# A change to a kernel

A Trainium2 kernel in raw Bass. Each change is traced through the code before it is run; then its result is given, and at the end why.

## The inputs

From the reference program:

~~~python
D_MODEL = 1024
BATCH = 1
SEQ = 512
DEPTH = 1
N_META = 16
ATT_HEADS = 4
ATT_HEAD_DIM = 64
ATT_V_DIM = 2 * ATT_HEAD_DIM
REC_HEADS = 4
REC_DK = 128
REC_DV = 128
ATT_WIDTH = ATT_HEADS * ATT_V_DIM
REC_WIDTH = REC_HEADS * REC_DV
MIX_WIDTH = ATT_WIDTH + REC_WIDTH
COL_SIZES = (
    ATT_HEADS * 2 * ATT_HEAD_DIM,
    ATT_HEADS * 2 * ATT_HEAD_DIM,
    ATT_WIDTH,
    REC_HEADS * REC_DK,
    REC_HEADS * REC_DK,
    REC_WIDTH,
    REC_WIDTH,
)
IN_COLS = sum(COL_SIZES)
SPLIT_POINTS = tuple(int(v) for v in np.cumsum(COL_SIZES)[:-1])
Q_BLOCK = 128
REC_CHUNK = 64
ROPE_THETA = 10000.0
PEER_HEADS = 8
PEER_QUERY_DIM = 256
N_KEYS = 128
N_EXPERTS = N_KEYS * N_KEYS
PEER_TOPK = 16
PEER_BLOCK = 128
EPS = 1e-6
DEPTH_2 = 4
N_MIXERS = 3
EXPAND = 2
D_INNER = EXPAND * D_MODEL
POOL_WINDOWS = (2, 4, 8, 16)
N_POOL_GROUPS = len(POOL_WINDOWS)
POOL_GROUP = D_INNER // N_POOL_GROUPS
CONV_WIDTH = 3
N_HEADS = 16
QK_NOPE_DIM = 128
QK_ROPE_DIM = 64
Q_LORA_RANK = 384
def setup_inputs(seed=0):
    out = dict(first_inputs(seed))
    for name, value in second_inputs(seed + 1).items():
        if name != "x":
            out[name + "_2"] = value
    return out
def setup_inputs(seed=0):
    import zlib
    import numpy as np
    out = dict(_drawn_inputs(seed))
    spreads = {}
    factors = {'diff_lambda_k2': 4.173,
     'pool_norm_2': 2.777,
     'pool_scale_2': 3.941,
     'conv_norm_2': 2.79,
     'mla_norm_2': 8.0,
     'mla_q_norm_2': 8.0,
     'mla_kv_norm_2': 8.0,
     'final_norm_2': 2.795}
    for name, (base, spread) in spreads.items():
        noise = np.random.default_rng([zlib.crc32(name.encode()), seed]).standard_normal(out[name].shape)
        drawn = base * np.exp(spread * noise) if base else spread * noise
        out[name] = __import__('jax').numpy.asarray(drawn.astype(out[name].dtype))
    for name, factor in factors.items():
        out[name] = (out[name] * factor).astype(out[name].dtype)
    return out
~~~

## The kernel

This version passes the check below. Parts that the changes do not touch are left out, as marked.

~~~python
import math
from contextlib import ExitStack
import numpy as np
import concourse.bass as bass
from concourse import mybir
F32 = mybir.dt.float32
F32R = mybir.dt.float32r
I32 = mybir.dt.int32
U32 = mybir.dt.uint32
ALU = mybir.AluOpType
ACT = mybir.ActivationFunctionType
AX_X = mybir.AxisListType.X
P = 128
D = 1024
KD = D // P
T = 512
TT = T // P
M = 16
TM = T + M
# ... lines 20 to 29 left out
KI = DI // P
WINDOWS = (2, 4, 8, 16)
MLA_HEADS = 16
QL, KL = 3, 2
MLA_SCALE = (128 + 64) ** -0.5
COLUMNS = 53200
STAGE = 64
AHEAD = 11
PER_STAGE = 10
TAIL = KEYS - AHEAD * TT - PER_STAGE * 8
RING = 4
# ... lines 41 to 47 stand in the diff
    for name, n in parts:
        out[name] = at
        at += n
    return out, at
SLAB_AT, N_FIRST = _starts(_FIRST, 0)
# ... lines 53 to 56 left out
BY_VECTOR = ("pin0", "pgrp0", "pout0", "cin", "cout", "pin1", "pgrp1", "pout1")
# ... lines 58 to 65 left out
            counts[slab] = n[who]
            if who:
                vector.add(slab)
    return counts, vector
LOW_N, VECTOR_SLABS = _low_counts()
# ... lines 71 to 77 stand in the diff
    for name, n in _FIRST + _SECOND:
        s0, t0 = SLAB_AT[name], TILE_AT[name]
        for i in range(n):
            if name == "av":
                t = i if i < 3 else 4
# ... lines 83 to 86 left out
            elif name.startswith(("wo", "wq")) or name in ("ak", "aq", "rf", "rq", "rg", "cin", "mz", "mlat") or name.startswith("pin"):
                t = i
            elif name in ("cout", "mout") or name.startswith("pout"):
# ... lines 90 to 92 left out
            elif name == "mqr":
                t = (8 * i + 7) // 3
            elif name == "mhead":
# ... lines 96 to 104 left out
NORMS = (("mix", 8), ("att", HEADS), ("rec", HEADS), ("ffn", 8), ("fin1", 8), ("pool0", 8), ("conv", 8), ("mla", 8), ("qlat", 3), ("kvlat", 2), ("pool1", 8), ("fin2", 8))
NORM_I = {name: i for i, (name, _) in enumerate(NORMS)}
NORM_K = dict(NORMS)
NORM_AT, _ = _starts(NORMS, 0)
STREAMED = ("ffn", "fin1", "conv", "mla", "pool1", "fin2")
SPLIT_AT, _ = _starts([(name, n) for name, n in NORMS if name in ("mix", "ffn", "pool0", "conv", "mla", "qlat", "kvlat", "pool1")], 0)
# ... lines 111 to 122 left out
class Steps:
# ... lines 124 to 129 left out
    def wait(self, n=None):
        self.eng.wait_ge(self.sem, at(self.n if n is None else n, self.i, self.per))
# ... lines 132 to 137 left out
def build(nc, a):
    with ExitStack() as ctx:
        psA = ctx.enter_context(nc.psum_tensor("ring_banks", [P, 4, 512], F32))
        psB = ctx.enter_context(nc.psum_tensor("work_banks", [P, 4, 512], F32))
# ... lines 142 to 157 left out
        hT = region("hT", KD, T)
        xn = region("xn", KD, T)
# ... lines 160 to 165 left out
        sq = region("sq", 2, TM)
        ms = region("ms", TM)
        rt = region("rt", TM)
# ... lines 169 to 177 left out
        def pcol(name, i=0, n=1):
            c = PAR_AT[name] + i
            return par[:, c:c + n]
# ... lines 181 to 280 left out
        mz = region("mz", KI, T)
        mz_lo = rounded("mz_lo", "mz", KI, T)
        lat = region("lat", QL + KL + 1, T)
        lat_hi = rounded("lat_hi", "lat", QL + KL, T)
        latn = region("latn", QL + KL, T)
# ... lines 286 to 311 left out
        xsc = sem("normed_scaled")
        xhi = sem("normed_hi_ready")
# ... lines 314 to 322 left out
        out_ = sem("tile_taken")
        sqr = sem("square_ready")
        squ = sem("square_summed")
        tot = sem("streamed_squares_summed")
        msr = sem("mean_square_ready")
        rtr = sem("root_ready")
        xnr = sem("normed_ready")
# ... lines 330 to 398 left out
        s_out = sem("output_written")
# ... lines 400 to 413 left out
        def _(sp):
            def load_slab(src, s, j, i=None):
                if s >= RING:
                    step = 0 if i is None else FREED[s] - FREED[s - RING]
                    sp.wait_ge(done, at(FREED[s - RING], i, step))
                piece = src[j] if i is None else src[bass.ds(i * RING + j, 1)].rearrange("o p n -> p (o n)")
                sp.dma_start(slot[s % RING], piece.rearrange("p (k m) -> p k m", k=8)).then_inc(loaded[s % RING], 16)
# ... lines 421 to 440 left out
            sp.dma_start(hT, a["xT"]).then_inc(s_in, 16)
            sp.dma_start(hM, a["metaT"]).then_inc(s_in, 16)
            sp.dma_start(const, a["const"]).then_inc(s_in, 16)
            sp.dma_start(par, a["par"]).then_inc(s_in, 16)
            layer("ak", 4)
            sp.dma_start(cosA, a["cosA"]).then_inc(s_tab, 16)
            sp.dma_start(sinA, a["sinA"]).then_inc(s_tab, 16)
            for name, n in _FIRST[1:]:
                layer(name, n)
                if name == "rf":
                    sp.wait_ge(xm_l, 1)
                    sp.dma_start(reset, a["reset"]).then_inc(s_tab3, 16)
                if name == "rq":
                    sp.wait_ge(s_rope, 2 * HEADS)
                    sp.dma_start(lgm, a["levels"]).then_inc(s_tab3, 16)
            for s in range(U_AT, U_AT + RING):
                load_slab(a["u"], s, s - U_AT)
            def next_u(u, i=None):
                s = U_AT + RING + u
                if u < KEYS - RING:
                    sp.wait_ge(done, at(FREED[s - RING], i, 4))
                    piece = a["u"][s - U_AT] if i is None else a["u"][bass.ds(i * 4 + (s - U_AT), 1)].rearrange("o p n -> (o p) n")
                    sp.dma_start(slot[s % RING], piece.rearrange("p (k m) -> p k m", k=8)).then_inc(loaded[s % RING], 16)
                sp.wait_ge(out_, at(TILE_AT["hid"] + u + 1, i, 4))
                dst = a["early"][u] if i is None else a["early"][bass.ds(i * 4 + u, 1)].rearrange("o p t -> (o p) t")
                sp.dma_start(dst, early[u % 4]).then_inc(p_hw[u % 4], 16)
# ... lines 467 to 469 left out
            for t in range(T // STAGE):
                for r in range(PER_STAGE):
                    next_u(AHEAD * TT + PER_STAGE * t + r)
                if t == 0:
                    sp.wait_ge(p_tc, TT)
                    sp.dma_start(vbuf[0], a["v"][0].rearrange("p (j d) -> p j d", j=4)).then_inc(p_v[0], 16)
                sp.wait_ge(p_st, STAGE // 4 * (t + 1))
# ... lines 477 to 479 left out
            def group(g, b, gi):
                vsrc = a["v"][g] if gi is None else a["v"][bass.ds(gi * 2 + g, 1)].rearrange("o p n -> (o p) n")
                gsrc = a["gates"][g] if gi is None else a["gates"][bass.ds(gi * 2 + g, 1)].rearrange("o i t n -> (o i) t n")
                if gi is not None:
                    sp.wait_ge(p_y, gi * 2 + (g - 1))
                sp.dma_start(gbuf[:, b].rearrange("p t r n -> p t (r n)"), gsrc).then_inc(p_g[b], 16)
                esrc = a["early"][4 * g:4 * g + 4] if gi is None else a["early"][bass.ds(gi * 8 + 4 * g, 4)]
                sp.dma_start(ge[:, b], esrc.rearrange("r p t -> p r t")).then_inc(p_hl[b], 16)
                if g:
                    sp.dma_start(vbuf[b], vsrc.rearrange("p (j d) -> p j d", j=4)).then_inc(p_v[b], 16)
            for b in range(2):
                sp.wait_ge(p_gw[b], T // STAGE // 2 * 2 * 16)
# ... lines 492 to 495 left out
            for b in range(4):
                sp.wait_ge(p_hw[b], KEYS // 4 * 16)
            with sp.Fori(0, 15) as i:
# ... lines 499 to 502 left out
            sp.wait_ge(xnr, NORM_AT["pool0"])
            sp.dma_start(rcnt, a["counts"]).then_inc(s_tab2, 16)
            for name, n in _SECOND:
                layer(name, n, first=name != "pin0")
                if name == "cout":
                    sp.wait_ge(done, TILE_AT["cout"] + 8)
                    sp.dma_start(posi.bitcast(I32), a["positions"]).then_inc(s_tab2, 16)
# ... lines 510 to 518 stand in the diff
            pool.wait_ge(s_ones, 1)
            def split_slab(s, i=None):
                pool.wait_ge(whr, at(slab_n(s), i, RING))
                w_hi, w_lo = slab(s)
                pool.tensor_tensor(w_lo, slot[s % RING], w_hi.bitcast(F32), ALU.subtract).then_inc(split, 1)
            def split_slabs(s0, n):
                with pool.Fori(0, n // RING) as i:
                    for r in range(RING):
                        split_slab(s0 + r, i)
                for s in range(s0 + n // RING * RING, s0 + n):
                    split_slab(s)
# ... lines 530 to 534 left out
            split_slabs(0, SLAB_AT["ri"])
            pool.wait_ge(s_rope, 2 * HEADS)
            pool.memset(pairT, 0.0).then_inc(g_z, 1)
            split_slabs(SLAB_AT["ri"], SLAB_AT["wo"] - SLAB_AT["ri"])
            pool.wait_ge(g_x, 1)
            pool.tensor_tensor(kd, kd, kk, ALU.mult).then_inc(g_q, 1)
            pool.wait_ge(g_x, 3)
            pool.tensor_tensor(qd, qd, q_rec, ALU.mult).then_inc(g_q, 1)
            split_slabs(SLAB_AT["wo"], SLAB_AT["sk"] - SLAB_AT["wo"])
            split_slabs(U_AT, KEYS)
# ... lines 545 to 551 stand in the diff
                n, k0, kn = NORM_I[name], NORM_AT[name], NORM_K[name]
                if n:
                    pe.wait_ge(msr, n)
                if name in STREAMED:
                    pe.wait_ge(squ, k0 + kn)
                    pe.matmul(psB[:, 3, :], ones, newt[:, 0:T], start=True, stop=True).then_inc(tot, 1)
                    return
                for k in range(kn):
                    pe.wait_ge(sqr, k0 + k + 1)
                    if meta:
                        pe.matmul(psB[:, 2, 0:M], ones, sq[:, (k0 + k) % 2, T:TM], start=(k == 0), stop=(k == kn - 1))
                    pe.matmul(psB[:, 3, :], ones, sq[:, (k0 + k) % 2, 0:T],
                              start=(k == 0), stop=(k == kn - 1)).then_inc(squ, 1)
            def norm_heads(name, keys=False):
                pe.wait_ge(msr, NORM_I[name])
                for h in range(HEADS):
                    k = NORM_AT[name] + h
                    if keys and h == HEADS - 1:
                        pe.wait_ge(g_k, HEADS)
                    pe.wait_ge(sqr, k + 1)
                    pe.matmul(psB[:, h, :], ones, sq[:, k % 2, 0:T], start=True, stop=True).then_inc(squ, 1)
            def free_bank(t, i=None, per=0):
                if t >= RING:
                    pe.wait_ge(out_, at(t - RING + 1, i, per))
                return psA[:, t % RING, :]
            def project8(name, n, x=(xh, xlo), meta=False, between=None, fresh=None):
                s0, t0 = SLAB_AT[name], TILE_AT[name]
                def tiles(r0, count, i, first=0):
                    for r in range(r0, r0 + count):
                        slab_in(pe, s0 + first + r, i)
                        free_bank(t0 + first + r, i, 4)
                    for k in range(8):
                        if fresh and count == 2:
                            pe.wait_ge(fresh[0], fresh[1] + k + 1)
                        for r in range(r0, r0 + count):
                            w = pick(slab(s0 + r), k)
                            if meta and k == 7:
                                pe.wait_ge(xm_l, 1)
                                for km in range(8):
                                    product(pe, psB[:, r, 0:M], pick(slab(s0 + r), km), pick((xmh, xmlo), km), km == 0, km == 7)
                            mm = product(pe, psA[:, (t0 + r) % RING, :], w, pick(x, k, slice(0, T)), k == 0, k == 7)
                            if k == 7:
                                mm.then_inc(done, 1)
                    if between:
# ... lines 596 to 604 stand in the diff
                            tiles(r, 1, i, first)
            def project16(name, x, ready, base=0):
                s0, t0 = SLAB_AT[name], TILE_AT[name]
                with pe.Fori(0, 2) as i:
                    for r in range(4):
                        bank = free_bank(t0 + r, i, 4)
                        for half in range(2):
                            if r == 0:
                                pe.wait_ge(ready, base + 8 * half + 8)
# ... lines 614 to 618 left out
            def tokens_first(name, meta_bank, between):
                s0, t0 = SLAB_AT[name], TILE_AT[name]
                for r in range(4):
                    between(r)
# ... lines 623 to 638 left out
            def rotate(j):
                pe.wait_ge(out_, j + 1)
# ... lines 641 to 644 left out
            def rotate_some(r):
                if r == 1:
                    pe.wait_ge(out_, TILE_AT["rf"] + 4)
# ... lines 648 to 656 left out
            pe.wait_ge(out_, TILE_AT["av"] + TT + 1)
            def filler(name, r):
                s0, t = SLAB_AT[name], TILE_AT[name] + r
                pe.wait_ge(out_, t)
# ... lines 661 to 750 left out
            pe.wait_ge(msr, NORM_I["att"] + 1)
# ... lines 752 to 759 left out
            pe.wait_ge(out_, TILE_AT["rg"] + 4)
# ... lines 761 to 792 left out
            pe.wait_ge(out_, TILE_AT["wq"] + 16)
# ... lines 794 to 855 left out
            pe.wait_ge(out_, TILE_AT["hid"] + KEYS)
            spread(0, None, first=True)
            spread(1, None)
            with pe.Fori(0, 14) as i:
# ... lines 860 to 863 left out
            pe.wait_ge(p_ya, KD)
            norm("fin1")
            def pool_layer(j):
                norm(f"pool{j}")
                project8(f"pin{j}", 32, fresh=(xnr, NORM_AT[f"pool{j}"]))
# ... lines 869 to 871 left out
                with pe.Fori(0, 2) as i:
                    for r in range(4):
                        slab_in(pe, s0 + r, i)
                        for half in range(2):
                            t = 2 * r + half
                            bank = free_bank(t0 + t, i, 8)
                            for k in range(4):
                                x = tuple(v[:, bass.ds(i * 8 + (t // 4 * 4 + k), 1), :].rearrange("p o n -> p (o n)")
                                          for v in (pooledh, pooled))
                                mm = product(pe, bank, pick(slab(s0 + r), 4 * half + k), x, k == 0, k == 3)
                            mm.then_inc(done, 1)
                project16(f"pout{j}", (xx, zb_lo), z_h, 16 * j)
            pool_layer(0)
            norm("conv")
# ... lines 886 to 901 stand in the diff
            s0, t0 = SLAB_AT["mqr"], TILE_AT["mqr"]
            def rotate_queries(t):
                pe.wait_ge(out_, t0 + t + 1)
                pe.wait_ge(s_rope, 2 * HEADS + max(t, 1))
                pe.matmul(psB[:, (t + 1) % 2, :], rot, qrope[:, t, :], start=True, stop=True).then_inc(s_perm, 1)
            for t in range(8):
                bank = free_bank(t0 + t)
                for k in range(QL):
# ... lines 910 to 912 left out
                    mm = product(pe, bank, pick(slab(s0 + w // 8), w % 8), pick((lat_hi, lat_lo), k), k == 0, k == QL - 1)
# ... lines 914 to 917 left out
            def head_tile(x, h, i):
                s = SLAB_AT["mhead"] + h
                t = TILE_AT["mhead"] + (x if h == 0 else 4 * h - 1 + x)
                w, ln = slab(s), (lat_hi, lat_lo)
                bank = free_bank(t, i, 16)
                if x == 0:
                    slab_in(pe, s, i)
                    for k in range(QL):
                        mm = product(pe, bank, pick(w, k), pick(ln, k), k == 0, k == QL - 1)
                elif x == 1:
                    for k in range(KL):
# ... lines 929 to 935 left out
            def mla_scores(c, i):
                h, n = divmod(c, TT)
                e, keys = h % 2, (n + 1) * P
                if n == 0:
                    pe.wait_ge(out_, at(TILE_AT["mhead"] + (2 if h == 0 else 4 * h + 1), i, 16))
# ... lines 941 to 955 left out
            def mla_weigh(c, i):
# ... lines 957 to 960 left out
                if n == 0:
                    free_bank(t, i, 16)
                    pe.wait_ge(out_, at(TILE_AT["mhead"] + (3 if h == 0 else 4 * h + 2), i, 16))
# ... lines 964 to 993 left out
        def _(act):
            def slab_high(s, i=None, per=RING):
                act.wait_ge(loaded[s % RING], at(16 * (s // RING + 1), i, 16 * per // RING))
                act.activation(whi[s % RING], slot[s % RING], ACT.Copy).then_inc(whr, 1)
            def norm(name, src, meta=None, ready=None, during=(), behind=()):
                n, k0, kn = NORM_I[name], NORM_AT[name], NORM_K[name]
                for k in range(kn):
                    if k0 + k >= 2:
                        act.wait_ge(squ, k0 + k - 1)
                    if ready:
                        act.wait_ge(ready[0], ready[1] + k + 1)
                    if meta:
                        act.activation(sq[:, (k0 + k) % 2, T:TM], meta(k), ACT.Square)
                    act.activation(sq[:, (k0 + k) % 2, 0:T], src(k), ACT.Square).then_inc(sqr, 1)
                    for s in during[k] if during else ():
                        slab_high(s)
                act.wait_ge(msr, n + 1)
                w = TM if meta else T
                act.activation(rt[:, 0:w], ms[:, 0:w], ACT.Abs_reciprocal_sqrt).then_inc(rtr, 1)
                for k in range(kn if name in SPLIT_AT else 0):
                    act.wait_ge(xsc, SPLIT_AT[name] + k + 1)
                    full, rounded_ = ((latn[:, k, :], lat_hi[:, k, :]) if name == "qlat" else
                                  (latn[:, QL + k, :], lat_hi[:, QL + k, :]) if name == "kvlat" else
                                  (xn[:, k, :], xh[:, k, :]))
                    act.activation(rounded_, full, ACT.Copy).then_inc(xhi, 1)
                if meta:
                    act.wait_ge(xm_s, 1)
                    act.activation(xmh, xm[:, 0:KD, :], ACT.Copy).then_inc(xm_h, 1)
                for s in behind:
                    slab_high(s)
            def squares(name, first, heads=range(HEADS)):
                for h in heads:
                    k = NORM_AT[name] + h
                    act.wait_ge(squ, k - 1)
                    act.activation(sq[:, k % 2, 0:T], mixed[:, first + h, :], ACT.Square).then_inc(sqr, 1)
            def root(name):
                act.wait_ge(msr, NORM_I[name] + 1)
                act.activation(head_root, head_ms, ACT.Abs_reciprocal_sqrt).then_inc(rtr, 1)
            def take(dst, t, i=None, per=0, func=ACT.Copy, rows=P, bank=None):
                act.wait_ge(done, at(t + 1, i, per))
                act.activation(dst, psA[0:rows, t % RING if bank is None else bank, :], func).then_inc(out_, 1)
# ... lines 1035 to 1058 left out
            for t in range(TT):
                act.activation(av[:, t, :], psA[:, (TILE_AT["av"] + t) % RING, :], ACT.Copy).then_inc(out_, 1)
            act.activation(av[0:M, TT, :], psB[0:M, 3, :], ACT.Copy).then_inc(out_, 1)
# ... lines 1062 to 1080 left out
            for n in range(HEADS * TT):
# ... lines 1082 to 1088 left out
                act.activation(wT[0:M, TT, :], meta_turned(i), ACT.Copy).then_inc(a_c, 1)
# ... lines 1090 to 1095 left out
                if i == TT - 1:
                    act.wait_ge(a_o, n + 1)
                    act.activation(mixed[:, h, :], psA[:, 3, :], ACT.Copy).then_inc(a_oc, 1)
# ... lines 1099 to 1107 left out
                if n == 3:
                    act.wait_ge(out_, TILE_AT["rq"] + 4)
                    act.activation(q_rec, q_rec, ACT.Silu).then_inc(g_qs, 1)
# ... lines 1111 to 1117 left out
            def take_keys(h):
                act.wait_ge(g_t, h + 1)
                act.activation(kdT[:, h, 0:TT, :], psA[:, 1 + h % 2, :].rearrange("p (a b) -> p a b", b=P), ACT.Copy)
                act.activation(kdT[0:M, h, TT, :], meta_keys(h), ACT.Copy).then_inc(g_k, 1)
# ... lines 1122 to 1131 left out
            act.wait_ge(out_, TILE_AT["rg"] + 4)
            act.activation(gate, gate, ACT.Silu).then_inc(g_gs, 1)
            for h in range(HEADS):
                act.wait_ge(g_o, h + 1)
                act.activation(mixed[:, HEADS + h, :], psA[:, h, :], ACT.Copy).then_inc(g_oc, 1)
# ... lines 1137 to 1140 left out
            norm("ffn", lambda k: hT[:, k, :], ready=(out_, TILE_AT["wo"]),
                 during=[(wo + 4 + k,) for k in range(6)] + [(), ()], behind=(wq + 2, wq + 3))
# ... lines 1143 to 1183 left out
            def stages(t0, i):
                for t in (t0, t0 + 1):
                    if t >= 2:
                        act.wait_ge(p_gw[t % 2], at(32 * (t // 2), i, 32))
                    for c in range(STAGE // 4):
                        q = c % 4
                        act.wait_ge(p_om, at(STAGE // 4 * t + c + 1, i, STAGE // 2))
                        act.activation(stage[t % 2].rearrange("p g r t -> p (g r) t")[:, :, 4 * c:4 * c + 4]
                                       .rearrange("p j t -> p t j"),
                                       psB[:, q, :].rearrange("p (t j) -> p t j", j=P), ACT.Copy).then_inc(p_st, 1)
# ... lines 1194 to 1198 left out
            def split_v_hi(b, gi):
                act.wait_ge(p_v[b], at(16, gi, 16))
                for r in range(4):
                    act.activation(vhi[b][:, r, :], vbuf[b][:, r, :], ACT.Copy).then_inc(p_vh, 1)
# ... lines 1203 to 1205 left out
            with act.Fori(0, 16) as i:
                for b in range(2):
                    split_v_hi(b, i)
            for r in range(RING):
                slab_high(SLAB_AT["pin0"] + r)
            norm("fin1", lambda k: hT[:, k, :], ready=(p_ya, 0))
            def pairs(s0):
                return [(s0 + 2 * k + 4, s0 + 2 * k + 5) for k in range(7)] + [()]
            def pool_layer(j):
                s0 = SLAB_AT[f"pin{j}"]
                norm(f"pool{j}", lambda k: hT[:, k, :], ready=(out_, TILE_AT["mout"]) if j else (xnr, NORM_AT["fin1"]),
                     during=pairs(s0 - 16) if j else (), behind=(s0 + 2, s0 + 3) if j else ())
                t0 = TILE_AT[f"pin{j}"]
                act.wait_ge(u_a, j + 1)
                def turn(m0, i):
                    for c in range(2):
                        if m0 or i is not None:
                            act.wait_ge(u_p, at(16 * j + m0 + c - 1, i, 2))
                        take(upad[:, c, M:TM], t0 + 2 * (m0 + c), i, 4)
                        slab_high(s0 + 2 * (m0 + c) + 4, i)
                        m = m0 + c if i is None else None
                        z = zb[:, m, :] if i is None else zb[:, bass.ds(i * 2 + m0 + c, 1), :].rearrange("p o n -> p (o n)")
                        take(z, t0 + 2 * (m0 + c) + 1, i, 4, func=ACT.Silu)
                        slab_high(s0 + 2 * (m0 + c) + 5, i)
                turn(0, None)
                with act.Fori(0, 7) as i:
                    turn(2, i)
# ... lines 1233 to 1239 stand in the diff
                if m:
                    act.wait_ge(c_y, at(m, i, 1))
                for x in range(4):
                    take(cbuf[:, x, :], TILE_AT["cin"] + 4 * m + x, i, 4, func=ACT.Silu if x == 3 else ACT.Copy)
                    slab_high(cin + 4 * m + x + 4, i)
# ... lines 1245 to 1269 stand in the diff
                    slab_high(head0 + t // 2 - 1)
            slab_high(head0 + 3)
            act.wait_ge(s_rope, 2 * HEADS + 9)
            def take_head(x, h, i):
                t = TILE_AT["mhead"] + (x if h == 0 else 4 * h - 1 + x)
                e = h % 2
                if x == 0:
                    rows = slice(64 * e, 64 * e + 64)
                    pair = (qrope[rows, h // 2, :] if i is None else
                            qrope[rows, bass.ds(i * 2 + h // 2, 1), :].rearrange("p o n -> p (o n)"))
                    act.activation(qrh[rows, e, :], pair, ACT.Copy)
                take((qh[:, e, :], kh[:, e, :], vh[:, e].rearrange("p a b -> p (a b)"))[x], t, i, 16)
# ... lines 1282 to 1288 left out
            def mla_head(h, i):
                for n in range(TT):
# ... lines 1291 to 1296 left out
                    act.activation(mpT[:, c % 2, 0:n + 1, :],
                                   psB[:, 2 + c % 2, 0:(n + 1) * P].rearrange("p (a b) -> p a b", b=P), ACT.Copy).then_inc(m_c, 1)
# ... lines 1299 to 1319 left out
            norm("fin2", lambda k: hT[:, k, :], ready=(out_, TILE_AT["pout1"]),
                 during=pairs(SLAB_AT["pout1"])[:6] + [(), ()])
        @block.vector
        def _(dve):
# ... lines 1324 to 1328 left out
            def norm(name, src, dst, g, meta=False, width=D, during=(), behind=()):
                n, k0, kn = NORM_I[name], NORM_AT[name], NORM_K[name]
                if name in STREAMED:
                    dve.wait_ge(tot, STREAMED.index(name) + 1)
                else:
                    dve.wait_ge(squ, k0 + kn)
                w = T
                if meta:
                    w = TM
                    dve.tensor_scalar(ms[:, T:TM], psB[:, 2, 0:M], 1.0 / width, EPS, ALU.mult, ALU.add)
                dve.tensor_scalar(ms[:, 0:T], psB[:, 3, :], 1.0 / width, EPS, ALU.mult, ALU.add).then_inc(msr, 1)
                for s in during:
                    slab_low(s)
                dve.wait_ge(rtr, n + 1)
                if n:
                    dve.wait_ge(xnr, k0)
                step(dve.scalar_tensor_tensor(newt[:, 0:w], rt[:, 0:w], -0.5, rt[:, 0:w], ALU.mult, ALU.mult))
                step.wait()
                step(dve.tensor_tensor(newt[:, 0:w], newt[:, 0:w], ms[:, 0:w], ALU.mult))
                step.wait()
                step(dve.scalar_tensor_tensor(rstd[:, 0:w], newt[:, 0:w], 1.5, rt[:, 0:w], ALU.add, ALU.mult))
                step.wait()
                wide = name in SPLIT_AT
                def lo(k):
                    dve.wait_ge(xhi, SPLIT_AT[name] + k + 1)
                    full, low, high = (v[:, k, :] if name == "qlat" else v[:, QL + k, :] if name == "kvlat" else v[:, k, :]
                                       for v in ((latn, lat_lo, lat_hi) if name.endswith("lat") else (xn, xlo, xh)))
                    dve.tensor_tensor(low, full, high.bitcast(F32), ALU.subtract).then_inc(xnr, 1)
                for k in range(kn):
                    dve.scalar_tensor_tensor(dst(k), src(k), g(k), rstd[:, 0:T], ALU.mult, ALU.mult).then_inc(xsc if wide else xnr, 1)
                    if wide and k:
                        lo(k - 1)
                if wide:
                    lo(kn - 1)
                if meta:
                    for k in range(kn):
                        ins = dve.scalar_tensor_tensor(xm[:, k, :], hM[:, k, :], g(k), rstd[:, T:TM], ALU.mult, ALU.mult)
                    ins.then_inc(xm_s, 1)
                    dve.wait_ge(xm_h, 1)
                    dve.wait_ge(xm_s, 1)
                    dve.tensor_tensor(xmlo, xm[:, 0:KD, :], xmh.bitcast(F32), ALU.subtract).then_inc(xm_l, 1)
                for s in behind:
                    slab_low(s)
            def norm_heads(name, first, g):
                mean, root, r = head_ms, head_root, head_rstd
                k0 = NORM_AT[name]
                dve.wait_ge(squ, k0 + HEADS)
                dve.tensor_scalar(mean, psBf, 1.0 / P, EPS, ALU.mult, ALU.add).then_inc(msr, 1)
                dve.wait_ge(rtr, NORM_I[name] + 1)
# ... lines 1378 to 1383 left out
                for h in range(HEADS):
                    m = mixed[:, first + h, :]
                    dve.scalar_tensor_tensor(m, m, g(h), r[:, h * T:(h + 1) * T], ALU.mult, ALU.mult).then_inc(xnr, 1)
            def norm_stream(name, dst=None, during=(), behind=()):
                norm(name, lambda k: hT[:, k, :], dst or (lambda k: xn[:, k, 0:T]), lambda k: pcol(name, k),
                     during=during, behind=behind)
            def add_square(name, k):
                x = NORM_AT[name] + k
                dve.wait_ge(sqr, x + 1)
                dve.wait_ge(squ, x)
                total, square = newt[:, 0:T], sq[:, x % 2, 0:T]
                ins = dve.tensor_tensor(total, total, square, ALU.add) if k else dve.tensor_copy(total, square)
                ins.then_inc(squ, 1)
            def add_tiles(name, then, upto=0):
                s0, t0 = SLAB_AT[name], TILE_AT[name]
                for k in range(KD):
                    dve.wait_ge(done, t0 + k + 1)
                    dve.tensor_tensor(hT[:, k, :], hT[:, k, :], psA[:, (t0 + k) % RING, :], ALU.add).then_inc(out_, 1)
                    if k:
                        add_square(then, k - 1)
                    for s in range(s0 + 2 * k + 3, min(s0 + 2 * k + 5, upto)):
                        slab_low(s)
                add_square(then, KD - 1)
# ... lines 1407 to 1412 left out
            dve.tensor_tensor(lb[:, 3, :], pcol("lb1", 0, 4), pcol("lb0", 0, 4), ALU.subtract).then_inc(s_lam, 1)
# ... lines 1414 to 1422 left out
            dve.wait_ge(out_, TILE_AT["rf"] + 4)
# ... lines 1424 to 1545 left out
            for h in range(HEADS):
                dve.wait_ge(xnr, NORM_AT["att"] + h + 1)
# ... lines 1548 to 1550 left out
            for h in range(HEADS):
                dve.wait_ge(xnr, NORM_AT["rec"] + h + 1)
# ... lines 1553 to 1556 left out
            dve.wait_ge(out_, TILE_AT["wo"] + 8)
# ... lines 1558 to 1561 left out
            def best16(rows):
                first, cut, second = [], [], []
                for row, rest, best, where in rows:
                    first.append(step(dve.max(best[:, 0:8], row)))
                for x, (row, rest, best, where) in enumerate(rows):
                    step.wait(first[x])
# ... lines 1568 to 1576 left out
            for tt in range(TT):
                dve.wait_ge(out_, TILE_AT["sk"] + 4 * tt + 4)
# ... lines 1579 to 1652 left out
            for d in range(KD):
                dve.wait_ge(p_yd, d + 1)
                bank = psA[:, d, :] if d < 4 else psB[:, d - 4, :]
                dve.tensor_tensor(hT[:, d, :], hT[:, d, :], bank, ALU.add).then_inc(p_ya, 1)
# ... lines 1657 to 1660 left out
            def pool_layer(j):
# ... lines 1662 to 1668 left out
                for g in range(len(WINDOWS)):
                    with dve.Fori(0, 2) as i:
                        step.enter(i, 2 * (g + 4))
                        for c in range(2):
                            m = 4 * g + c
                            slab_low(s0 + 2 * m + 3, i)
                            dve.wait_ge(out_, at(t0 + 2 * m + 1, i, 4))
# ... lines 1676 to 1695 left out
                dve.wait_ge(out_, t0)
                s0 = SLAB_AT[name]
                with dve.Fori(0, 2) as i:
                    step.enter(i, 8)
                    for r in range(8):
                        dve.wait_ge(done, at(t0 + r + 1, i, 8))
                        z = zb[:, bass.ds(i * 8 + r, 1), :].rearrange("p o n -> p (o n)")
                        dve.scalar_tensor_tensor(z, psA[:, (t0 + r) % RING, :],
                                                 par[:, bass.ds(i * 8 + (PAR_AT[f"pscale{j}"] + r), 1)], z,
                                                 ALU.mult, ALU.mult).then_inc(out_, 1)
                        dve.wait_ge(out_, at(t0 + r + 1, i, 8))
# ... lines 1707 to 1715 left out
                add_tiles(f"pout{j}", "fin2" if j else "conv", s0 + 16 + 2 * (j == 0))
                dve.wait_ge(out_, TILE_AT[f"pout{j}"] + 8)
            dve.wait_ge(xnr, NORM_AT["fin1"] + KD)
            pool_layer(0)
            step(dve.memset(chpad[:, 0:2], 0.0))
            cin = SLAB_AT["cin"]
            norm_stream("conv", behind=(cin + 2,))
            def conv_w(k, m, i):
                c = PAR_AT["convw"] + 16 * k + m
                return par[:, c:c + 1] if i is None else par[:, bass.ds(i + c, 1)]
            with dve.Fori(0, 16) as i:
                step.enter(i, 7)
                t0 = TILE_AT["cin"]
                c, h, b, z = (cbuf[:, x, :] for x in range(4))
                dve.wait_ge(out_, at(t0 + 2, i, 4))
                step(dve.tensor_tensor(chpad[:, 2:T + 2], c, h, ALU.mult))
                step.wait()
                slab_low(cin + 3, i)
# ... lines 1734 to 1739 left out
                slab_low(cin + 4, i)
                dve.wait_ge(out_, at(t0 + 3, i, 4))
                step(dve.tensor_tensor(cacc[:, 1, :], cacc[:, 0, :], b, ALU.mult))
                step.wait()
                slab_low(cin + 5, i)
                dve.wait_ge(out_, at(t0 + 4, i, 4))
                step(dve.tensor_tensor(cacc[:, 0, :], cacc[:, 1, :], z, ALU.mult))
                step.wait()
                low, high = (v[:, bass.ds(i, 1), :].rearrange("p o n -> p (o n)") for v in (yb, yh))
                step(dve.tensor_copy(high, cacc[:, 0, :]))
                step.wait()
                dve.tensor_tensor(low, cacc[:, 0, :], high.bitcast(F32), ALU.subtract).then_inc(c_y, 1)
# ... lines 1752 to 1760 stand in the diff
            freq = const[:, CONST_AT["invfreq"]:CONST_AT["invfreq"] + 1]
            step(dve.tensor_scalar(ang, ang, freq, None, ALU.mult))
            step.wait()
            turn = 2.0 * math.pi
            c1 = 6.28125
            c2 = float(np.float32(np.round((turn - c1) * 2.0 ** 20) / 2.0 ** 20))
            c3 = turn - c1 - c2
            magic = 1.5 * 2.0 ** 23
            for dst, quarter in ((sin2, 0.0), (cos2, 0.25)):
# ... lines 1770 to 1776 left out
                for c in (c1, c2, c3):
                    step(dve.scalar_tensor_tensor(dst, rn, -c, src, ALU.mult, ALU.add))
                    step.wait()
                    src = dst
# ... lines 1781 to 1788 stand in the diff
            step.wait()
            for t in range(-1, 8):
                dve.wait_ge(s_perm, 2 * HEADS + t + 2)
                dve.wait_ge(s_rope, 2 * HEADS + t + 1)
                raw = lat[:, QL + KL, :] if t < 0 else qrope[:, t, :]
# ... lines 1794 to 1805 left out
            def mla_gate(h, i):
                t = TILE_AT["mhead"] + (63 if h == MLA_HEADS - 1 else 4 * h + 6)
                dve.wait_ge(out_, at(t + 1, i, 16))
                z, low, high = ((v[:, h, 0:T] if i is None else v[:, bass.ds(i * 4 + h, 1), 0:T].rearrange("p o n -> p (o n)"))
                                for v in (mz, mz_lo, xx))
# ... lines 1811 to 1840 left out
            add_tiles("mout", "pool1")
            dve.wait_ge(out_, TILE_AT["mout"] + 8)
            pool_layer(1)
            norm_stream("fin2")
def _tiles(w):
    k, n = w.shape
    return w.reshape(k // P, P, n // P, P).transpose(2, 1, 0, 3)
def _slabs(tiles):
    n, _, k, _ = tiles.shape
    flat = tiles.transpose(0, 2, 1, 3).reshape(n * k, P, P)
    return flat.reshape(n * k // 8, 8, P, P).transpose(0, 2, 1, 3).reshape(-1, P, SLAB)
# ... lines 1852 to 1878 left out
def _layout(x):
    f = np.ascontiguousarray
# ... lines 1881 to 1886 left out
    w1 = np.concatenate([rows[n] if n in rows else _slabs(_tiles(part[n])) for n in ("ak", "aq", "rf", "av", "rq", "ri", "rg")] +
                        [_slabs(_tiles(x["w_out"][0])), _slabs(_tiles(x["peer_w_query"][0])), sub])
    u = x["peer_u"][0].reshape(P, KEYS, KD, P).transpose(1, 3, 2, 0).reshape(KEYS, P, SLAB)
    v = x["peer_v"][0].reshape(P, KEYS // 4, 4, D).transpose(1, 0, 2, 3).reshape(KEYS // 4, P, 4 * D)
    def pool(j):
        w = _tiles(x["pool_w_in_2"][j])
        w = np.stack([w[0:KI], w[KI:]], axis=1).reshape(2 * KI, P, KD, P)
        grp = np.concatenate([_tiles(g) for g in x["pool_w_grp_2"][j]])
        return [_slabs(w), _slabs(grp), _slabs(_tiles(x["pool_w_out_2"][j]))]
    c = _tiles(x["conv_w_in_2"][0]).reshape(4, KI, P, KD, P)
    conv = [_slabs(np.stack([c[1], c[2], c[0], c[3]], axis=1).reshape(4 * KI, P, KD, P)),
            _slabs(_tiles(x["conv_w_out_2"][0]))]
    w = x["mla_w_in_2"][0]
    kr = w[:, 640:704]
    qup = x["mla_w_q_up_2"][0].reshape(QL * P, MLA_HEADS, 192)
    kvup = x["mla_w_kv_up_2"][0].reshape(KL * P, MLA_HEADS, 256)
    heads = []
    for h in range(MLA_HEADS):
        t = np.concatenate([qup[:, h, 0:P].reshape(QL, P, P), kvup[:, h, 0:P].reshape(KL, P, P),
                            kvup[:, h, P:].reshape(KL, P, P), np.zeros((1, P, P), np.float32)])
        heads.append(t.transpose(1, 0, 2).reshape(P, SLAB))
    mla = [_slabs(_tiles(w[:, 704:])), _slabs(_tiles(np.concatenate([w[:, 0:640], kr, kr], axis=1))),
           _slabs(_tiles(qup[:, :, P:].reshape(QL * P, MLA_HEADS * 64))), np.stack(heads),
           _slabs(_tiles(x["mla_w_out_2"][0]))]
    w2 = np.concatenate(pool(0) + conv + mla + pool(1))
    par = [_columns(x[n].reshape(-1)) for n in ("mix_norm_w", "ffn_norm_w", "final_norm_w")]
    par += [_columns(x["pool_norm_2"][0]), _columns(x["pool_norm_2"][1])]
    par += [_columns(x[n].reshape(-1)) for n in ("conv_norm_2", "mla_norm_2", "final_norm_2", "mla_q_norm_2", "mla_kv_norm_2")]
    par += [_columns(x["pool_scale_2"][0]), _columns(x["pool_scale_2"][1]), _columns(x["conv_w_2"].reshape(-1)),
            _columns(x["rec_lb_logits"][0]), _columns(x["rec_lb_logits"][1]), _columns(x["rec_norm_w"].reshape(-1)),
            _columns(x["diff_subln_w"].reshape(-1))]
    lam = np.concatenate([x[n].reshape(-1) for n in ("diff_lambda_q1", "diff_lambda_k1", "diff_lambda_q2", "diff_lambda_k2")])
    par.append(np.broadcast_to(lam, (P, 256)))
    return dict(
        xT=f(x["x"][0].reshape(T, KD, P).transpose(2, 1, 0)), metaT=f(x["meta_tokens"].reshape(M, KD, P).transpose(2, 1, 0)),
        w1=f(w1), w2=f(w2), u=f(u), v=f(v), par=f(np.concatenate(par, axis=1)),
        positions=f(np.broadcast_to(x["positions_2"].astype(np.int32), (P, T))), **_constants())
def kernel(**inputs):
    import concourse.bacc as bacc
    from concourse.bass_utils import run_bass_kernel_spmd
    arrays = _layout({k: np.asarray(v) for k, v in inputs.items()})
# ... lines 1928 to 1931 left out
    a["out"] = nc.dram_tensor("out", (P, KD, T), F32, kind="ExternalOutput").ap()
    build(nc, a)
    r = run_bass_kernel_spmd(nc, [arrays], core_ids=[0])
    return np.asarray(r.results[0]["out"]).transpose(2, 1, 0).reshape(1, T, D)
~~~

## The check

Each version is built for the chip and then run in the instruction-level simulator with its race detector on. The run must end, and the outputs must be finite and agree with the reference within bounds. A version can fail by a data race, a semaphore race, a deadlock, NaN or inf, wrong values, a read of memory that it has not written, or a refusal by the build. The simulator fills memory that was never written with NaN and refuses most reads of bytes that still belong to an earlier tile.

## Change 1, to the kernel above

~~~diff
--- before.py
+++ after.py
@@ -41,7 +41,7 @@
 SLAB = 8 * P
 _FIRST = (("ak", 4), ("aq", 4), ("rf", 4), ("av", 4), ("rq", 4), ("ri", 4), ("rg", 4), ("wo", 8), ("wq", 16), ("sk", 2))
 _SECOND = (("pin0", 32), ("pgrp0", 8), ("pout0", 16), ("cin", 64), ("cout", 16),
-           ("mz", 16), ("mlat", 6), ("mqr", 3), ("mhead", 16), ("mout", 16),
+           ("mlat", 6), ("mz", 16), ("mqr", 3), ("mhead", 16), ("mout", 16),
            ("pin1", 32), ("pgrp1", 8), ("pout1", 16))
 def _starts(parts, at):
     out = {}
@@ -71,7 +71,7 @@
 TILE_AT, N_TILES = _starts(
     (("ak", 4), ("aq", 4), ("rf", 4), ("av", 5), ("rq", 4), ("ri", 5), ("rg", 4), ("wo", 8), ("wq", 16), ("sk", 16),
      ("hid", KEYS), ("pin0", 32), ("pgrp0", 16), ("pout0", 8), ("cin", 64), ("cout", 8),
-     ("mz", 16), ("mlat", 6), ("mqr", 8), ("mhead", 64), ("mout", 8),
+     ("mlat", 6), ("mz", 16), ("mqr", 8), ("mhead", 64), ("mout", 8),
      ("pin1", 32), ("pgrp1", 16), ("pout1", 8)), 0)
 def _freed():
     need = {}
@@ -510,9 +510,10 @@
                 if name == "mout":
                     sp.wait_ge(done, TILE_AT["mout"] + 8)
                     sp.dma_start(rcnt, a["counts"]).then_inc(s_tab2, 16)
-            sp.wait_ge(xnr, NORM_AT["fin2"] + KD)
-            sp.dma_start(a["out"], xn[:, :, 0:T]).then_inc(s_out, 16)
-            sp.wait_ge(s_out, 16)
+            for k in range(KD):
+                sp.wait_ge(xnr, NORM_AT["fin2"] + k + 1)
+                sp.dma_start(a["out"][:, k, :], xn[:, k, :]).then_inc(s_out, 16)
+            sp.wait_ge(s_out, 16 * KD)
         @block.gpsimd
         def _(pool):
             pool.memset(ones, 1.0).then_inc(s_ones, 1)
@@ -545,7 +546,7 @@
             with pool.Fori(0, 16) as i:
                 for b in range(2):
                     split_v(b, i)
-            split_slabs(SLAB_AT["mz"], SLAB_AT["pin1"] - SLAB_AT["mz"])
+            split_slabs(SLAB_AT["mlat"], SLAB_AT["pin1"] - SLAB_AT["mlat"])
         @block.tensor
         def _(pe):
             def norm(name, meta=False):
@@ -596,9 +597,9 @@
                         between(r0)
                 if fresh:
                     tiles(0, 2, None)
-                for r in range(2 if fresh else 0, 4 if fresh or n == 4 else 0):
+                for r in range(2 if fresh else 0, 4 if fresh or between or n == 4 else 0):
                     tiles(r, 1, None)
-                first = 4 if fresh else 0
+                first = 4 if fresh or between else 0
                 if n - first >= 4 and (fresh or n > 4):
                     with pe.Fori(0, (n - first) // 4) as i:
                         for r in range(4):
@@ -886,16 +887,20 @@
             project8("cin", 64, fresh=(xnr, NORM_AT["conv"]))
             project16("cout", (yh, yb), c_y)
             norm("mla")
-            project8("mz", 16, fresh=(xnr, NORM_AT["mla"]))
-            for r in range(6):
+            project8("mlat", 4, fresh=(xnr, NORM_AT["mla"]))
+            for r in range(4, 6):
                 s, t = SLAB_AT["mlat"] + r, TILE_AT["mlat"] + r
                 slab_in(pe, s)
                 bank = free_bank(t)
                 for k in range(8):
                     mm = product(pe, bank, pick(slab(s), k), pick((xh, xlo), k, slice(0, T)), k == 0, k == 7)
                 mm.then_inc(done, 1)
-            norm("qlat")
-            norm("kvlat")
+                if r == 4:
+                    norm("qlat")
+            def norm_keys(r):
+                if r == 0:
+                    norm("kvlat")
+            project8("mz", 16, between=norm_keys)
             pe.wait_ge(out_, TILE_AT["mlat"] + 6)
             pe.matmul(psB[:, 0, :], rot, lat[:, QL + KL, :], start=True, stop=True).then_inc(s_perm, 1)
             pe.wait_ge(xnr, NORM_AT["kvlat"] + KL)
@@ -1233,7 +1238,7 @@
                 for r in range(RING, 8 + RING):
                     slab_high(SLAB_AT[f"pgrp{j}"] + r)
             pool_layer(0)
-            cin, mz0 = SLAB_AT["cin"], SLAB_AT["mz"]
+            cin, mz0, lat0 = SLAB_AT["cin"], SLAB_AT["mz"], SLAB_AT["mlat"]
             norm("conv", lambda k: hT[:, k, :], ready=(out_, TILE_AT["pout0"]), during=pairs(cin - 16),
                  behind=(cin + 2, cin + 3))
             def conv_turn(m, i):
@@ -1245,25 +1250,50 @@
             conv_turn(0, None)
             with act.Fori(0, 15) as i:
                 conv_turn(1, i)
-            norm("mla", lambda k: hT[:, k, :], ready=(out_, TILE_AT["cout"]), during=pairs(mz0 - 16),
-                 behind=(mz0 + 2, mz0 + 3))
-            with act.Fori(0, 4) as i:
+            norm("mla", lambda k: hT[:, k, :], ready=(out_, TILE_AT["cout"]), during=pairs(lat0 - 16),
+                 behind=(lat0 + 2, lat0 + 3))
+            def take_lat(r):
+                take(lat[:, r, :], TILE_AT["mlat"] + r)
+                slab_high(lat0 + 4 + r)
+            def take_mz(r):
+                take(mz[:, r, :], TILE_AT["mz"] + r, func=ACT.Silu)
+                slab_high(mz0 + 4 + r)
+            def lat_squares(name, first):
+                act.wait_ge(out_, TILE_AT["mlat"] + first + NORM_K[name])
+                for k in range(NORM_K[name]):
+                    x = NORM_AT[name] + k
+                    act.wait_ge(squ, x - 1)
+                    act.activation(sq[:, x % 2, 0:T], lat[:, first + k, :], ACT.Square).then_inc(sqr, 1)
+            def lat_root(name):
+                act.wait_ge(msr, NORM_I[name] + 1)
+                act.activation(rt[:, 0:T], ms[:, 0:T], ACT.Abs_reciprocal_sqrt).then_inc(rtr, 1)
+            def lat_highs(name, first):
+                for k in range(NORM_K[name]):
+                    act.wait_ge(xsc, SPLIT_AT[name] + k + 1)
+                    act.activation(lat_hi[:, first + k, :], latn[:, first + k, :], ACT.Copy).then_inc(xhi, 1)
+            for r in range(QL):
+                take_lat(r)
+            lat_squares("qlat", 0)
+            for r in range(QL, 6):
+                take_lat(r)
+            lat_root("qlat")
+            lat_squares("kvlat", QL)
+            lat_highs("qlat", 0)
+            take_mz(0)
+            take_mz(1)
+            lat_root("kvlat")
+            lat_highs("kvlat", QL)
+            take_mz(2)
+            take_mz(3)
+            with act.Fori(0, 3) as i:
                 for r in range(4):
-                    take(mz[:, bass.ds(i * 4 + r, 1), :].rearrange("p o n -> p (o n)"), TILE_AT["mz"] + r, i, 4, func=ACT.Silu)
-                    slab_high(mz0 + 4 + r, i)
-            for r in range(6):
-                take(lat[:, r, :], TILE_AT["mlat"] + r)
-                if r < 5:
-                    slab_high(SLAB_AT["mlat"] + 4 + r)
-            act.wait_ge(out_, TILE_AT["mlat"] + 6)
-            norm("qlat", lambda k: lat[:, k, :])
-            norm("kvlat", lambda k: lat[:, QL + k, :])
+                    take(mz[:, bass.ds(i * 4 + (4 + r), 1), :].rearrange("p o n -> p (o n)"), TILE_AT["mz"] + 4 + r, i, 4, func=ACT.Silu)
+                    slab_high(mz0 + 8 + r, i)
             act.wait_ge(m_ang, 1)
             act.activation(sin2, sin2, ACT.Sin).then_inc(m_tab, 1)
             act.wait_ge(m_ang, 2)
             act.activation(cos2, cos2, ACT.Sin).then_inc(m_tab, 1)
             head0 = SLAB_AT["mhead"]
-            slab_high(head0)
             for t in range(8):
                 take(qrope[:, t, :], TILE_AT["mqr"] + t)
                 if t in (4, 6):
@@ -1752,9 +1782,11 @@
                 dve.wait_ge(c_y, i + 1)
                 slab_low(cin + 6, i)
                 step.leave(16)
-            add_tiles("cout", "mla", SLAB_AT["mz"])
+            add_tiles("cout", "mla", SLAB_AT["mlat"])
             dve.wait_ge(out_, TILE_AT["cout"] + 8)
             norm_stream("mla")
+            norm("qlat", lambda k: lat[:, k, :], lambda k: latn[:, k, :], lambda k: pcol("qlat", k), width=QL * P)
+            norm("kvlat", lambda k: lat[:, QL + k, :], lambda k: latn[:, QL + k, :], lambda k: pcol("kvlat", k), width=KL * P)
             dve.wait_ge(s_tab2, 32)
             step(dve.tensor_copy(ang, posi.bitcast(I32)))
             step.wait()
@@ -1781,8 +1813,6 @@
                 step(dve.tensor_scalar(dst, dst, quarter * turn, None, ALU.add))
                 step.wait()
                 dve.tensor_scalar(dst, dst, 3.1415925, -3.1415925, ALU.min, ALU.max).then_inc(m_ang, 1)
-            norm("qlat", lambda k: lat[:, k, :], lambda k: latn[:, k, :], lambda k: pcol("qlat", k), width=QL * P)
-            norm("kvlat", lambda k: lat[:, QL + k, :], lambda k: latn[:, QL + k, :], lambda k: pcol("kvlat", k), width=KL * P)
             dve.wait_ge(m_tab, 2)
             sign = const[:, CONST_AT["sign"]:CONST_AT["sign"] + 1]
             step(dve.tensor_scalar(sin2, sin2, sign, None, ALU.mult))
~~~

### Trace

Step 1. Hunks in order.
- `_SECOND`: `mlat` moves ahead of `mz` in slab order.
- `TILE_AT`: the same swap in tile order.
- sync: the output goes out as KD DMAs, gated on `xnr`, counted on `s_out`.
- gpsimd: the split range starts at `mlat`.
- `project8`: `between` now also unrolls the first four tiles and sets `first` to 4.
- PE: `mlat` goes first, `norm("qlat")` follows tile 4, and `norm("kvlat")` is passed as `between` to the `mz` product. Touches psB bank 3, `sq`, `squ`, `msr`.
- ACT: takes and squares are reordered; `slab_high(head0)` is dropped.
- DVE: the two latent norms move before the angle work, and `add_tiles` stops at `mlat`.

Step 2. Numbers. `_FIRST` holds 54 slabs and `u` 128, so `pin0` starts at 182, `cin` 238, `cout` 302, `mlat` 318, `mz` 324, `mqr` 340, `mhead` 343. Tiles: `hid` 70, `pin0` 198, `cin` 254, `cout` 318, `mlat` 326, `mz` 332, `mqr` 348. `mqr` and later names keep their numbers. `NORM_AT`: `mla` 48, `qlat` 56, `kvlat` 59, `pool1` 61, `fin2` 69. `NORM_I`: `qlat` 8, `kvlat` 9.

Step 3. Output DMAs. `fin2` is not in `SPLIT_AT`, so each `dve.scalar_tensor_tensor(dst(k), ...)` increments `xnr` itself. The wait for `NORM_AT["fin2"] + k + 1` therefore covers column block k. The DMAs share `s_out`, but the only wait is for the full `16 * KD`, so no partial count is trusted. This closes on `sp.wait_ge(s_out, 16 * KD)`.

Step 4. Are all slab highs still made? `behind` gives lat0+2 and lat0+3. `pairs(lat0 - 16)` covers the `cout` slabs from its fifth on and the first two of `mlat`. `take_lat` r = 0..5 gives 322..327, which are mlat 4, 5 and mz 0..3. `take_mz` r = 0..3 gives 328..331. The loop gives mz0+8+r+4i: 332..335, 336..339, then 340..343. The last, 343, is `head0`, so the dropped line is covered. Lows: DVE stops at 318 and gpsimd starts at 318. The body of `layer` is left out, so its loading order is not judged here.

Step 5. Can the new interleaving deadlock before `kvlat`? PE runs `mlat` tiles 326..329 and then 330, which needs `out_` >= 327, met by `take_lat(0)`. Slab 322 is raised in that same take. PE's `norm("qlat")` then waits for `sqr` 57..59. ACT's squares for x = 56, 57, 58 wait for `squ` 55, 56, 57; the last needs PE's first `qlat` sum, which needs `sqr` 57. Both sides advance. PE tile 331 needs slab 323 from `take_lat(1)`. ACT then takes tiles 3..5, waits for `msr` 9, and squares `kvlat`. No cycle appears.

Step 6. Scratch on ACT and DVE. `lat_root("kvlat")` overwrites `rt` after `msr` 10. DVE raises that after `qlat`'s `rstd` step has been waited on, so the old `rt` reads are finished. DVE rewrites `ms` for `kvlat` after it has passed `dve.wait_ge(rtr, n + 1)` for `qlat`. Both close.

Step 7. The callback. `tiles` ends with `if between:` and `between(r0)`, at the level of its own body and with no test of `i`. The call is `project8("mz", 16, between=norm_keys)`, with `if r == 0: norm("kvlat")`. Unrolled part: `tiles(0, 1, None)` calls `norm_keys(0)` once, and r = 1, 2, 3 do nothing. Then `first` = 4, n - first = 12, and `n > 4` holds, so `with pe.Fori(0, (n - first) // 4)` runs three trips. Each trip has `for r in range(4): tiles(r, 1, i, first)`. Does trip r = 0 call the norm again? `r0` is 0 there, and `norm_keys` looks only at that. So `norm("kvlat")` is emitted in the loop body too and runs three more times, after mz tiles 4, 8 and 12.

Step 8. What do the repeats wait for? `pe.wait_ge(msr, n)` has n = 9, already passed; `pe.wait_ge(sqr, k0 + k + 1)` is 60 and 61, also passed. Each repeat writes `psB[:, 3, :]` twice and raises `squ` by 2.

Step 9. Is the first repeat ordered after DVE's read of the real sum? DVE waits for `squ` >= 61 and then reads `psB[:, 3, :]` into `ms`, raising `msr` to 10. PE never asks for `msr` 10 here. Its indirect gates before the first repeat are those of tiles 333 to 336. Tile 336 needs `out_` >= 333, that is `take_mz(0)`, and slab 328, raised right after it. On ACT, `take_mz(0)` and `take_mz(1)` stand before `lat_root("kvlat")`, which is the first line to wait for `msr` 10. What ACT has seen by then is `xsc` for the `qlat` columns. DVE issues those before the `kvlat` mean-square read, so they do not cover it. The gpsimd split of slab 328 depends only on `whr`, and the load of 328 only on `done`. Nothing orders the repeat's write after the DVE read.

Step 10. Consequence. A TensorE write and a VectorE read touch bank 3 of psB in the same quadrants with no semaphore between them. The Trainium skill's PSUM page says such a pair must be guarded by semaphore per bank and quadrant, and that the hardware does not arbitrate. The repeat also opens with `start=True`, so the bank briefly holds a partial sum. Trips 2 and 3 are safe: tiles 340 and 344 need takes that ACT makes after `lat_root("kvlat")`.

Step 11. Later effect. `squ` ends at 67 instead of 61. For `pool1`, `pe.wait_ge(squ, k0 + kn)` is 69, so it is met after two of the eight `add_square` increments, and `newt` would be summed while DVE still adds to it. That is another unordered access, met later.

Step 12. Weighing. The output DMAs, slab coverage and latent order close. The repeated `kvlat` sum is certain in the emitted program, and its first trip has no ordering path to the DVE read. The inflated `squ` count comes later and can give further races or wrong values. The forecast is a data race on psB bank 3.

Verdict before the run: it passes the check (chance of passing: 4 in 100).

### Result

The version failed with a data race.

~~~text
PsumBankConflict: PSUM bank conflict (core 0): PE WRITE(work_banks) and the earlier DVE READ(work_banks) both use PSUM bank 7, partitions 0-31, and nothing orders them: the earlier instruction is DVE instruction #2829 and engine PE is only synchronized with DVE instructions through #2826.
Prior Instruction I-16377 : DVE TensorScalarPtr wait:S[square_summed]>=61 out=[dt.float32@ms_66_set:[[528, 128], [1, 512]]] in=[dt.float32@work_banks_set+1536:[[2048, 128], [1, 512]], 0.00390625, 0.000001] op0=AluOpType.mult reverse0=False op1=AluOpType.add reverse1=False apply_transpose=False is_tensor_scalar_addr=False is_scalar_tensor_tensor=False is_tensor_tensor_scan=False negate_second_output=False  update:S[mean_square_ready]++1
Current Instruction I-8416 :  PE Matmult wait:S[square_ready]>=60 out=[dt.float32@work_banks_set+1536:[[2048, 128], [1, 512]]] in=[dt.float32@sq_65_set+528:[[1056, 128], [1, 512]], dt.float32@ones_70_set:[[128, 128], [1, 128]]] start_tensor_calc=True stop_tensor_calc=False tile_size=(128, 128) tile_position=(0, 0)  update:S[square_summed]++1
~~~

## Trying a fix

Step 9 found this: the first looped `norm("kvlat")` is the PE write behind `square_ready` >= 60, and DVE #2829, behind `square_summed` >= 61, is the real read of bank 7; PE knows DVE only through #2826. The repair must emit that norm once, locally to its callback.

~~~diff
--- before.py
+++ after.py
@@ -898,7 +898,8 @@
                 if r == 4:
                     norm("qlat")
+            keys_left = ["kvlat"]
             def norm_keys(r):
-                if r == 0:
-                    norm("kvlat")
+                if keys_left:
+                    norm(keys_left.pop())
             project8("mz", 16, between=norm_keys)
             pe.wait_ge(out_, TILE_AT["mlat"] + 6)
~~~

The unrolled `tiles(0, 1, None)` empties `keys_left`, so the loop body emits no norm. `squ` then ends `kvlat` at 61, and the `pool1` wait for 69 counts all eight squares again. Other callers of `between` are untouched. The remaining risk is what the stop hid: latent regions overlaid on operands of the `mz` product, or the left-out body of `layer` with the new slab order. The printed counts close, so a pass is likelier than not. Chance of passing: 80 in 100.

The patched version gave wrong values.

~~~text
output 0 (1, 512, 1024): relative error 1.013e+00 (under 2e-2 is asked for); farthest at (0, 313, 449): -6.922527313232422 for 6.083279609680176
~~~

### A second try, on top of the first

The first try removed the race: this run ends and only its values are wrong. A second fault, hidden behind the first, now shows: 1.013 against a bound of 2e-2. Change 1 swaps `mlat` and `mz` in `_SECOND` and `TILE_AT`, but `_layout` still packs `w2` as `_slabs(_tiles(w[:, 704:]))`, sixteen `mz` slabs, and then the six latent slabs. Slab order says 318 to 323 are `mlat`, so those six products use the first six gate slabs. Slabs 324 to 339 as `mz` get the last ten gate slabs and then the six latent ones. Both groups total 22 slabs, so `mqr` and later names stay right, and neither counts nor shapes complain. The repair must pack in the order of `_SECOND`; restoring the old slab order instead would undo the change.

~~~diff
--- before.py
+++ after.py
@@ -1937,5 +1937,5 @@
                             kvup[:, h, P:].reshape(KL, P, P), np.zeros((1, P, P), np.float32)])
         heads.append(t.transpose(1, 0, 2).reshape(P, SLAB))
-    mla = [_slabs(_tiles(w[:, 704:])), _slabs(_tiles(np.concatenate([w[:, 0:640], kr, kr], axis=1))),
+    mla = [_slabs(_tiles(np.concatenate([w[:, 0:640], kr, kr], axis=1))), _slabs(_tiles(w[:, 704:])),
            _slabs(_tiles(qup[:, :, P:].reshape(QL * P, MLA_HEADS * 64))), np.stack(heads),
            _slabs(_tiles(x["mla_w_out_2"][0]))]
~~~

The 768 latent columns now fill slabs 318 to 323 and the 2048 gate columns fill 324 to 339, as PE reads them. The patch moves host data only, so instructions, waits and space stay those of a run that ended without a race. `par` is indexed by name and needs no swap. The risk left is another value fault in the reordered latent takes or in left-out lines, which the wrong weights could have hidden. Chance of passing: 94 in 100.

The patched version passed the check.

The pass bears out both repairs together; only the callback repair was also run without the other, and it ended without a race (the patched version was not run on a chip). They cure both faults: the repeats are not emitted and the latent and gate products get their own weights. No wait is added. The new slab order, the unrolled `mz` tiles and the per-column output all stay, so nothing of the change is given up. No other printed place needs mending.

## Why change 1 failed

Two engines on one bank and quadrant must be ordered. The rule stands in the message and in the Trainium skill's page on PSUM, which has a chip raising `PSUM_COLLISION` and returning wrong data when they coincide, so harm there is possible (not run). Before the change `norm("kvlat")` stood outside any loop.

The second rule is that slabs are found by position, so the host must pack `w2` in `_SECOND`'s order, as it did before the change.

The trace in hindsight. The verdict line was wrong: it says that the change passes the check, although steps 7 to 10 reach the race, step 12 forecasts it, and the line's own chance of passing is 4 in 100.

The place no step visited is `_layout`. Step 2 renumbers `mlat` to 318 and `mz` to 324 as if the weights followed, and step 4 checks that slabs are raised and split, not what they hold. Comparing the `mla` list with `_SECOND` would have shown the second fault, which the first run stopped too early to reach.

Step 11's `squ`, six too high, agrees with the code: `pool1`'s wait for 69 would pass after two of the eight `add_square` increments. No run reached it. The patched version lacks it, since no repeat remains.

To carry over. When a callback is handed to a helper that both unrolls and loops, count its calls inside the loop and check each repeat's PSUM write against the other engines' accesses to that bank and quadrant. When a slab table is reordered, compare the host-side packing list with it.
